# A change to a kernel

A Trainium2 kernel in raw Bass. Each change is traced through the code before it is run; then its result is given, and at the end why.

## The inputs

From the reference program:

~~~python
D_MODEL = 1024
BATCH = 1
SEQ = 1024
DEPTH = 1
CHUNK = 64
Q_BLOCK = 128
EPS = 1e-6
MAX_STREAM_OFFSET = 4096
D_RNN = D_MODEL
LRU_BLOCK_W = 256
LRU_BLOCKS = D_RNN // LRU_BLOCK_W
CONV_W = 4
LRU_C = 8.0
MLA_HEADS = 16
V_HEAD = D_MODEL // MLA_HEADS
QK_NOPE = 64
QK_ROPE = 32
QK_HEAD = QK_NOPE + QK_ROPE
Q_LORA = 768
KV_LORA = 256
ROPE_THETA = 10000.0
N_BRANCH = 2
IN_SPLITS = (D_RNN, D_RNN, Q_LORA, KV_LORA, QK_ROPE, N_BRANCH * D_MODEL)
D_IN = sum(IN_SPLITS)
N_GROUPS = 4
EXPERTS_PER_GROUP = 8
N_EXPERTS = N_GROUPS * EXPERTS_PER_GROUP
TOP_K = 2
D_EXPERT = 256
MOE_BLOCK = 128
D_MIX = D_MODEL
HG_WIDTH = D_MIX // 2
HG_HEADS = 4
HG_DK = HG_WIDTH // HG_HEADS
HG_DV = HG_WIDTH // HG_HEADS
HG_CHUNK = 64
POOL_WIDTH = D_MIX - HG_WIDTH
POOL_WINDOWS = (2, 4, 8, 16)
POOL_GROUPS = len(POOL_WINDOWS)
POOL_CG = POOL_WIDTH // POOL_GROUPS
IN_COLS = 4 * HG_WIDTH + POOL_WIDTH
N_EXPERTS_2 = 64
TOP_K_2 = 8
N_GROUP = 8
TOPK_GROUP = 4
ROUTED_SCALE = 2.5
LN_EPS = 1e-5
def setup_inputs(seed=0):
    out = dict(first_inputs(seed))
    for name, value in second_inputs(seed + 1).items():
        if name != "x":
            out[name + "_2"] = value
    return out
def setup_inputs(seed=0):
    import zlib
    import numpy as np
    out = dict(_drawn_inputs(seed))
    spreads = {}
    factors = {'lru_ba': 8.0,
     'lru_bx': 5.554,
     'q_a_g': 3.809,
     'q_norm_g': 7.464,
     'k_norm_g': 3.047,
     'router_group_b': 4.269,
     'router_expert_b': 3.017,
     'router_bias_2': 2.818}
    for name, (base, spread) in spreads.items():
        noise = np.random.default_rng([zlib.crc32(name.encode()), seed]).standard_normal(out[name].shape)
        drawn = base * np.exp(spread * noise) if base else spread * noise
        out[name] = __import__('jax').numpy.asarray(drawn.astype(out[name].dtype))
    for name, factor in factors.items():
        out[name] = (out[name] * factor).astype(out[name].dtype)
    return out
~~~

## The kernel

This version passes the check below. Parts that the changes do not touch are left out, as marked.

~~~python
from contextlib import ExitStack
import numpy as np
import concourse.bass as bass
from concourse import mybir
F32 = mybir.dt.float32
I32 = mybir.dt.int32
U32 = mybir.dt.uint32
ALU = mybir.AluOpType
ACT = mybir.ActivationFunctionType
AX = mybir.AxisListType.X
P = 128
S = 1024
D = 1024
T = S // P
C = D // P
BANK = 512
# ... lines 17 to 21 left out
HEADS, NOPE, ROPE, VH = 16, 64, 32, 64
QK = NOPE + ROPE
Q_LORA, KV_LORA = 768, 256
ROPE_THETA = 10000.0
E1, GROUPS1, K1 = 32, 4, 2
E2, GROUPS2, K2, TOPG2 = 64, 8, 8, 4
F_EXP = 256
PART = P // 2
# ... lines 30 to 38 left out
def start_at_one(eng, *sems):
    for sem in sems:
        eng.sem_inc(sem, 1)
# ... lines 42 to 50 left out
def phase(nc):
    ctx = ExitStack()
    ns = Names()
    ns.ctx = ctx
# ... lines 55 to 64 left out
    ns.sb = lambda name, shape, dt=F32: ctx.enter_context(nc.sbuf_tensor(f"{name}_{n}", shape, dt))
# ... lines 66 to 74 left out
def begin(nc, A, G, gain_of, dst, mask_d, wcol, wgate):
    ph = phase(nc)
    with ph.ctx:
# ... lines 78 to 128 left out
        def _(pe):
            pe.wait_ge(loaded, 16 * len(VROW))
            pe.wait_ge(made, 4)
            nc.tensor.transpose(vps[:, 0:VROWS], vrow[:], G.ident[0:VROWS, 0:VROWS]).then_inc(vec_t, 1)
# ... lines 133 to 141 left out
        def _(a):
# ... lines 143 to 151 left out
            for to, src in ((G.qg, A["q_norm_g"]), (G.kg, A["k_norm_g"])):
                a.dma_start(to[:], src.to_broadcast([P, src.shape[1]])).then_inc(G.rows_in, 16)
# ... lines 154 to 166 left out
        def _(v):
# ... lines 168 to 181 left out
            for t in range(T):
# ... lines 183 to 190 left out
                d.tensor_scalar(diag[:, t % 2, :], G.ident[:], rstd[:, one], None, ALU.mult).then_inc(diag_ready, 1)
# ... lines 192 to 195 left out
    first, n = VROW[name]
# ... lines 197 to 209 left out
def lru(nc, A, G, spare, sum_d, y_d, wcol, wgate, w_low, ps):
    ph = phase(nc)
# ... lines 212 to 217 left out
    with ph.ctx:
# ... lines 219 to 248 left out
        def _(sp):
            sp.dma_start(w_low, w_in[:, :, 2 * D:2 * D + Q_LORA + KV_LORA + ROPE]).then_inc(G.low_in, 16)
            with sp.Fori(0, NBLK - 1) as b:
                for k in range(3):
                    sp.wait_ge(group_ready, b * GROUPS + k + 1)
                    sp.dma_start(wcol[:, k], w_in[:, :, bass.ds((b + 1) * LRU_W + COL[k], LRU_W)]).then_inc(w_in_sem[k], 16)
                sp.wait_ge(group_ready, b * GROUPS + GROUPS)
                for k, src in enumerate((wa_d, wx_d)):
                    sp.dma_start(wgate[:, k], src[bass.ds(b + 1, 1)].rearrange("o p c n -> p (o c) n")).then_inc(wg_in, 16)
        @block.gpsimd
        def _(pool):
            nc.gpsimd.memset(zero[:], 0.0).then_inc(cleared, 1)
            pool.wait_ge(cleared, 1)
            for rows in spare:
                pool.dma_start(rows[S:S + P, :], zero[:, 0:rows.shape[1]]).then_inc(zero_out, 16)
# ... lines 264 to 266 left out
            pool.wait_ge(zero_out, 16 * (len(spare) + T + 1 + NB1 - S * K1 // P))
# ... lines 268 to 346 left out
        def _(v):
# ... lines 348 to 411 left out
            with v.Fori(0, NBLK) as b:
# ... lines 413 to 453 left out
                d.tensor_tensor(G.ya[:, bass.ds(b * B, B), :], hh[:], gate[:], ALU.mult).then_inc(block_done, 1)
                assert st.n == N_STEPS, st.n
def persistent(nc, ctx):
    G = Names()
    sb = lambda name, shape, dt=F32: ctx.enter_context(nc.sbuf_tensor(name, shape, dt))
    G.h = sb("h", [P, T, D])
    G.vec = sb("vec", [P, VROWS])
    G.ident = sb("ident", [P, P])
    G.ones = sb("ones", [P, P])
    G.tri = sb("tri", [P, P])
    G.iota = sb("iota", [P, P])
    G.tok = sb("tok", [P, T])
    G.qg = sb("qg", [P, QK])
    G.kg = sb("kg", [P, QK])
    G.sin = sb("sin", [P, T, ROPE // 2])
    G.cos = sb("cos", [P, T, ROPE // 2])
    G.decay = sb("decay", [P, C])
    G.posi = sb("posi", [P, T], I32)
    G.y_slot = sb("y_slot", [P, T, K1], I32)
    G.y_share = sb("y_share", [P, T, K1])
    return G
def low_rank(nc, G, pe, acc, w_low, t):
    pe.wait_ge(G.low_in, 16)
    for k in range(3):
        c0, width = k * (Q_LORA // 2), Q_LORA // 2 if k < 2 else KV_LORA + ROPE
# ... lines 479 to 482 left out
def mla_project(nc, A, G, qk_d, v_d, w_low, ps):
    ph = phase(nc)
# ... lines 485 to 487 left out
    HALF_Q = Q_LORA // 2
    KV_W = KV_LORA + ROPE
# ... lines 490 to 492 left out
    TURN = 4
    with ph.ctx:
# ... lines 495 to 503 left out
        stage = ph.sb("stage", [QK, 4, 2 * TURN, P])
# ... lines 505 to 529 left out
        def _(sp):
            sp.dma_start(w_uq[:], A["w_uq"].rearrange("l (c p) n -> p (l c) n", p=P)).then_inc(w_in1, 16)
            sp.dma_start(w_ukv[:], A["w_ukv"].rearrange("l (c p) n -> p (l c) n", p=P)).then_inc(w_in2, 16)
            for t in range(T):
                sp.wait_ge(acc_taken, number["up", t, NQ + NKV - 1] + 1)
                sp.dma_start(v_d[t * P:(t + 1) * P, :], vv[:].rearrange("p h d -> p (h d)")).then_inc(v_out, 16)
                for n in range(TURNS // 2):
                    sp.wait_ge(ht_taken, t * TURNS + 2 * n + 2)
                    s, first = divmod(n * 2 * TURN, HEADS)
                    sp.dma_start(qk_d[s, first:first + 2 * TURN, :, t * P:(t + 1) * P].rearrange("h p t -> p h t"),
                                 stage[:, n]).then_inc(st_out[n], 16)
# ... lines 541 to 544 left out
        def _(pe):
            def low_groups(t):
                for k in range(3):
# ... lines 548 to 551 left out
                    width = HALF_Q if k < 2 else KV_W
# ... lines 553 to 592 left out
            pe.sem_inc(acc_ready, 3)
# ... lines 594 to 602 left out
        def _(a):
            s = nc.scalar
            st = Steps(a, act)
            def take_low(t):
                if t:
                    a.wait_ge(tr_ready, t)
                for k in range(3):
# ... lines 610 to 616 left out
                    width = HALF_Q if k < 2 else KV_LORA
                    s.activation(low[:, c0:c0 + width], acc[:, n % 4, 0:width], ACT.Copy).then_inc(acc_taken, 1)
# ... lines 619 to 725 left out
def attention(nc, A, G, qk_d, v_d, mask_d, w_gate):
    ph = phase(nc)
# ... lines 728 to 743 left out
    with ph.ctx:
# ... lines 745 to 777 left out
        def _(sp):
            def load(head, u):
                sp.dma_start(qk[0:QK, u], qk_h[bass.ds(head, 1)].rearrange("o p s t -> p (o s) t")).then_inc(qk_in[u], 16)
            def load_values(pair, u):
                sp.dma_start(vv[:, u], v_rows[bass.ds(pair, 1)].rearrange("o p t d -> p (o t) d")).then_inc(v_in[u], 16)
# ... lines 783 to 799 left out
        def _(pe):
# ... lines 801 to 810 left out
            def turn_probs(s):
# ... lines 812 to 821 left out
                for b, src in enumerate(blocks):
                    last = nc.tensor.transpose(turn_b[:, b, :], src, G.ident[:])
                last.then_inc(b_ready, 1)
            def values(s):
# ... lines 826 to 834 left out
                for b in range(t + 1):
                    for a, of in ((0, s - 2), (1, s)):
                        rows = slice(a * VH, (a + 1) * VH)
# ... lines 838 to 850 left out
        def _(a):
# ... lines 852 to 856 left out
            def take_out(n):
                p, h = divmod(n, 2)
                a.wait_ge(o_ready, 4 * (n + 1))
                out = G.yb[:, bass.ds(p, 1), :].rearrange("p o (x c) -> p (o x) c", x=4)
# ... lines 861 to 881 left out
        def _(v):
# ... lines 883 to 887 left out
            def scale(s):
                one = slice(s % 8, s % 8 + 1)
# ... lines 890 to 914 left out
def merge(nc, A, G, rows_d, logits, w_gate):
    ph = phase(nc)
    HC = C // 2
    with ph.ctx:
# ... lines 919 to 922 left out
        W_ROUTE = GROUPS1 + E1
# ... lines 924 to 936 left out
        block = ph.ctx.enter_context(nc.Block())
# ... lines 938 to 940 left out
        def _(sp):
# ... lines 942 to 951 left out
            with nc.allow_non_contiguous_dma("small router matrices"):
                for name, n in (("router_group_w", GROUPS1), ("router_expert_w", E1)):
# ... lines 954 to 956 left out
            for t in range(T):
                sp.wait_ge(rows_ready, t + 1)
                sp.dma_start(rows_d[t * P:(t + 1) * P, 0:D], rows[:, t % 2, :]).then_inc(row_out[t % 2], 16)
# ... lines 960 to 962 left out
        def _(pe):
# ... lines 964 to 976 left out
            def turn(t):
# ... lines 978 to 980 left out
                for c in range(C):
                    last = nc.tensor.transpose(tp[:, c, :], rows[:, t % 2, c * P:(c + 1) * P], G.ident[:])
                last.then_inc(turned, 1)
            def route(t):
# ... lines 985 to 987 left out
                for kc in range(C):
                    for half in range(2):
                        at = t * P + half * PART
                        last = nc.tensor.matmul(lps[half * PART:(half + 1) * PART, t, :], G.ya[:, kc, at:at + PART],
# ... lines 992 to 1027 left out
        def _(v):
# ... lines 1029 to 1040 left out
            for t in range(T):
                v.wait_ge(o_ready, t + 1)
                d.tensor_tensor(G.x2[:, t, :], G.x2[:, t, :], ps_o[:, t % 2, :], ALU.add).then_inc(o_taken, 1)
                one = slice(t, t + 1)
# ... lines 1045 to 1064 left out
def load_head(sp, A, G, h, n):
    w_in = A["w_in_2"].rearrange("l (c p) (k h n) -> (l h) p c k n", p=P, h=HG_HEADS, n=P)
    sp.dma_start(G.w_head[:, n], w_in[bass.ds(h, 1), :, :, [1, 0, 2, 3][n], :].rearrange("o p c n -> p (o c) n")
# ... lines 1068 to 1072 left out
def take_sums(nc, A, G, y_d, rows, cols, near):
    ph = phase(nc)
    with ph.ctx:
# ... lines 1076 to 1080 left out
        block = ph.ctx.enter_context(nc.Block())
        @block.gpsimd
        def _(pool):
            for t in range(T):
                for k, (to, came) in enumerate(((near, near_in), (far, far_in))):
                    nc.gpsimd.indirect_dma_start(to[:, t, :], None, y_d, bass.IndirectOffsetOnAxis(
# ... lines 1087 to 1092 left out
        def _(pe):
            for t in range(T):
# ... lines 1095 to 1097 left out
                for c in range(C):
                    last = nc.tensor.transpose(tp[:, t % 2, c, :], rows[:, t, c * P:(c + 1) * P], G.ident[:])
# ... lines 1100 to 1117 left out
def route1(nc, A, G, lg):
    ph = phase(nc)
    PER = E1 // GROUPS1
    with ph.ctx:
        bias = ph.sb("bias", [P, GROUPS1 + E1])
# ... lines 1123 to 1134 left out
        block = ph.ctx.enter_context(nc.Block())
        @block.sync
        def _(sp):
            sp.dma_start(bias[:, 0:GROUPS1], A["router_group_b"].to_broadcast([P, GROUPS1])).then_inc(loaded, 16)
            sp.dma_start(bias[:, GROUPS1:], A["router_expert_b"].to_broadcast([P, E1])).then_inc(loaded, 16)
            for e in range(W_EARLY):
# ... lines 1141 to 1149 left out
        def _(v):
            d = nc.vector
            st = Steps(v, dve)
            W = GROUPS1 + E1
            v.wait_ge(loaded, 32)
            st(d.tensor_tensor(lg, lg, bias[:, None, :].to_broadcast([P, T, W]), ALU.add))
# ... lines 1156 to 1184 left out
            d.tensor_copy(G.e, eidx[:, :, 0:K1]).then_inc(to_sig, 1)
# ... lines 1186 to 1191 left out
            st(d.tensor_tensor(G.w, G.w, pgrp[:, :, None].to_broadcast([P, T, K1]), ALU.mult))
SH_UNITS = [(f, half) for half in range(HALF) for f in range(F_EXP // P)]
# ... lines 1194 to 1208 left out
def shared_silu(nc, G, a, n):
    f, half = SH_UNITS[n]
    a.wait_ge(G.sh_gu_ready, n + 1)
    nc.scalar.activation(G.sh_hid[:, f, half * BANK:(half + 1) * BANK], G.sh_ps[:, n % 2, 0, :], ACT.Silu
# ... lines 1213 to 1218 left out
def shared_out(nc, G, pe, t):
# ... lines 1220 to 1223 left out
    for h in range(HALF):
        for f in range(F_EXP // P):
            last = nc.tensor.matmul(out[:, h * BANK:(h + 1) * BANK], G.sh_hid[:, f, t * P:(t + 1) * P],
                                    G.sh_dn[:, f, h * BANK:(h + 1) * BANK], start=f == 0, stop=f == F_EXP // P - 1)
# ... lines 1228 to 1233 left out
def dispatch(nc, G, K, E, NB, rows_d, sum_d=None, scores=None):
    ph = phase(nc)
    with ph.ctx:
# ... lines 1237 to 1243 left out
        before = room("before", (T + 1) * E).rearrange("p (t e) -> p t e", e=E)
# ... lines 1245 to 1251 left out
        slot_f = ph.sb("slot_f", [P, T, K])
        slot = ph.sb("slot", [P, T, K], I32)
        half_i = ph.sb("half_i", [P, 2, T, K], I32)
        half_f = ph.sb("half_f", [P, 2, T, K])
        lo = room("lo", 2 * K * P).rearrange("p (s k n) -> p s k n", s=2, k=K)
        hi = room("hi", 2 * K * NB).rearrange("p (s k n) -> p s k n", s=2, k=K)
# ... lines 1258 to 1276 left out
        block = ph.ctx.enter_context(nc.Block())
        @block.sync
        def _(sp):
            if scores is None:
                for e in range(W_EARLY, W1):
                    load_expert(sp, G, e, e)
            if scores is not None:
                sp.wait_ge(dense_ready, 1)
                with nc.allow_non_contiguous_dma("weights by row"):
                    sp.dma_start(rows_d[0:S, D:D + E].rearrange("(t p) e -> p t e", p=P), dense[:]).then_inc(dense_out, 16)
# ... lines 1287 to 1292 left out
        def _(pool):
            g = nc.gpsimd
            pool.wait_ge(slots_ready, 1)
            for b in range(2):
                g.tensor_copy(G.idx[:, b:b + 1], G.slot_tok[:, b:b + 1]).then_inc(idx_ready, 1)
            pool.wait_ge(idx_ready, 2)
            if scores is not None:
# ... lines 1300 to 1306 stand in the diff
            if scores is not None:
                shared_unit(nc, G, pe, 1)
            pe.wait_ge(sums_ready, 1)
            for t in range(T):
# ... lines 1311 to 1316 left out
            for a in range(2):
                last = nc.tensor.matmul(row_ps[:, a * P:(a + 1) * P], be[:, a:a + 1], G.ident[:], start=True, stop=True)
            last.then_inc(be_row, 1)
            for t in range(T):
                pe.wait_ge(hot, t + 1)
                pe.wait_ge(scaled, t + 1)
                for k in range(K):
                    for half in range(2):
                        hs = slice(half * PART, (half + 1) * PART)
                        last = nc.tensor.matmul(tok_ps[hs], lo[:, t % 2, k, hs], hi[:, t % 2, k, :],
                                                start=t == 0 and k == 0, stop=t == T - 1 and k == K - 1)
# ... lines 1328 to 1345 left out
        def _(v):
# ... lines 1347 to 1350 left out
            st(d.tensor_scalar(side[:], G.tok[:, 0:1], float(PART), float(S + P), ALU.is_ge, ALU.mult))
# ... lines 1352 to 1354 left out
            if scores is None:
                hots = [dest, before[:, 1:, :]]
                for k in range(K):
# ... lines 1358 to 1382 left out
            st(d.tensor_scalar(cnt[:], cps, float(PART - 1), None, ALU.add))
# ... lines 1384 to 1401 left out
            st(d.scalar_tensor_tensor(out=dest[:], in0=first_b[:, None, :].to_broadcast([P, T, E]),
                                      scalar=float(PART), in1=rank, op0=ALU.mult, op1=ALU.add))
# ... lines 1404 to 1409 left out
            st(d.tensor_scalar(slot_f[:], top[:, :, 0:K], -1.0, None, ALU.add))
# ... lines 1411 to 1419 left out
            iota_b = G.iota[:, None, :].to_broadcast([P, K, P])
            iota_n = G.iota[:, None, 0:NB].to_broadcast([P, K, NB])
            for t in range(T):
# ... lines 1423 to 1426 left out
                st(d.tensor_tensor(lo[:, t % 2], half_f[:, 1, t, :, None].to_broadcast([P, K, P]), iota_b, ALU.is_equal))
                d.tensor_tensor(hi[:, t % 2], half_f[:, 0, t, :, None].to_broadcast([P, K, NB]), iota_n,
# ... lines 1429 to 1450 left out
            else:
# ... lines 1452 to 1456 left out
                for k in range(K):
                    st(d.tensor_tensor(by_slot[:, k, 0], G.w[:, :, 0], late[:, k], ALU.mult))
                    st(d.tensor_tensor(by_slot[:, k, 1], G.w[:, :, 1], late[:, 1 - k], ALU.mult))
                st.join()
# ... lines 1461 to 1467 stand in the diff
                     src[bass.ds(e, 1)].rearrange("o p n -> p (o n)")).then_inc(G.gu_in[slot], 16)
def load_down(sp, G, e, slot):
    sp.dma_start(G.w_dn[:, slot].rearrange("p c n -> p (c n)"),
                 G.wd_v[bass.ds(e, 1)].rearrange("o p n -> p (o n)")).then_inc(G.dn_in[slot], 16)
# ... lines 1472 to 1474 left out
def expert_state(nc, G, W, wg_d, wu_d, wd_d):
    FC = F_EXP // P
    G.gu_in = [nc.alloc_semaphore(f"gu_in{i}_{nc.next_id()}") for i in range(W)]
    G.dn_in = [nc.alloc_semaphore(f"dn_in{i}_{nc.next_id()}") for i in range(W)]
    G.wg_v = wg_d.rearrange("l e (p c) n -> (l e) p (c n)", c=C)
    G.wu_v = wu_d.rearrange("l e (p c) n -> (l e) p (c n)", c=C)
    G.wd_v = wd_d.rearrange("l e (p c) n -> (l e) p (c n)", c=FC)
def experts(nc, G, E, NB, W, rows_d, out_d, loaded, stage, work, by_slot=False, then=()):
    ph = phase(nc)
    FC = F_EXP // P
    with ph.ctx:
        w_gu, w_dn = G.w_gu, G.w_dn
        idx_y = ph.sb("idx_y", [P, 2], I32)
        mark_y = ph.sb("mark_y", [P, 2])
# ... lines 1489 to 1502 stand in the diff
        y_ps = ph.ps("y_ps", [P, D])
        (g_ready, d_ready, g_staged, d_staged, idx_ready, idx_y_ready, x_turned, x_ready, gu_ready,
         silu_done, hid_ready, h_turned, h_ready, y_ready, share_in, share_ready, y_taken, y_out0, y_out1) = ph.sems(
            "g_ready d_ready g_staged d_staged idx_ready idx_y_ready x_turned x_ready gu_ready "
            "silu_done hid_ready h_turned h_ready y_ready share_in share_ready y_taken y_out0 y_out1")
        x_in, y_out = G.xb_in, [y_out0, y_out1]
        PAIRS = (NB + 1) // 2
        block = ph.ctx.enter_context(nc.Block())
# ... lines 1511 to 1521 left out
        def _(sp):
            def landed_gate_up(slot, count):
                sp.wait_ge(G.gu_in[slot], count)
                sp.sem_inc(g_ready, 1)
            def landed_down(slot, count):
                sp.wait_ge(G.dn_in[slot], count)
                sp.sem_inc(d_ready, 1)
            def blocks_to(e):
                at = e - (W - 1)
                return sp.value_load(G.first[0:1, bass.ds(at, 1)], min_val=1, max_val=NB)
            def turn(j, u, first):
                e, base = j * W + (W + u), j * 32
                sp.wait_ge(gu_ready, blocks_to(e))
                load_gate_up(sp, G, e, u)
                if not first:
                    sp.wait_ge(y_ready, 1 + blocks_to(e - 1))
                    load_down(sp, G, e - 1, (u - 1) % W)
                landed_gate_up((u - 1) % W, base + (32 if u == 0 else 64))
                landed_down((u - 2) % W, j * 16 + (16 if u < 2 else 32))
            for e in range(loaded, W):
                load_expert(sp, G, e, e)
            for e in range(W - 1):
                landed_gate_up(e, 32)
                if e < W - 2:
                    landed_down(e, 16)
            rounds, rest = divmod(E - W, W)
            for u in range(W):
                turn(0, u, u == 0)
            with sp.Fori(1, rounds) as j:
                for u in range(W):
# ... lines 1552 to 1554 left out
            sp.wait_ge(y_ready, 1 + blocks_to(E - 1))
            load_down(sp, G, E - 1, (E - 1) % W)
            if then:
                sp.wait_ge(gu_ready, blocks_to(E))
            for place, row in then:
                sp.dma_start(place, row.to_broadcast([P, D])).then_inc(G.ln_in, 16)
            landed_gate_up((E - 1) % W, (E - 1) // W * 32 + 32)
            for e in (E - 2, E - 1):
                landed_down(e % W, e // W * 16 + 16)
        @block.gpsimd
        def _(pool):
            g = nc.gpsimd
            def gather(b, slot):
# ... lines 1568 to 1574 stand in the diff
                for a, to in enumerate((share, share_b)):
                    e = pool.value_load(G.blk_e[0:1, a, bass.ds(b, 1)], min_val=0, max_val=E - 1)
                    last = g.tensor_copy(to[:, slot:slot + 1], xb[:, slot, bass.ds(e + D, 1)])
                last.then_inc(share_in, 1)
            def scatter(b, slot, landed, others):
# ... lines 1580 to 1582 left out
                g.tensor_tensor(idx_y[:, slot:slot + 1], G.slot_tok[:, bass.ds(b, 1)], G.side, ALU.add).then_inc(idx_y_ready, 1)
# ... lines 1584 to 1587 left out
                g.indirect_dma_start(out_d, bass.IndirectOffsetOnAxis(ap=idx_y[:, slot:slot + 1], axis=0),
# ... lines 1589 to 1618 left out
        def _(pe):
            def turn_rows(b, slot, landed):
                pe.wait_ge(x_in[slot], landed)
                for c in range(C):
                    last = nc.tensor.transpose(x_ps[:, c, :], xb[:, slot, c:D:C], G.ident[:])
                last.then_inc(x_turned, 1)
            def step(i, slot, rounds):
# ... lines 1626 to 1647 stand in the diff
                pe.wait_ge(d_ready, e + 1)
                pe.wait_ge(d_staged, i)
                pe.wait_ge(h_ready, i)
                pe.wait_ge(y_taken, 1 + i - 1)
                ws = e % W
                for h in range(D // BANK):
                    cs = slice(h * BANK, (h + 1) * BANK)
                    for c in range(FC):
                        nc.tensor.matmul(y_ps[0:PART, cs], hid_t[:, c, 0:PART],
                                         w_dn[:, bass.ds(ws, 1), c, cs].rearrange("p o n -> p (o n)"),
                                         start=c == 0, stop=c == FC - 1)
                        last = nc.tensor.matmul(y_ps[PART:P, cs], hid_t[:, c, PART:P], st_dn[:, c, cs],
                                                start=c == 0, stop=c == FC - 1)
                last.then_inc(y_ready, 1)
            start_at_one(pe, y_ready)
            turn_rows(0, 0, 16)
# ... lines 1664 to 1680 stand in the diff
                        a.wait_ge(y_out[1 - slot], rounds)
                    if by_slot:
                        s.activation(y[:, 1 - slot, :], y_ps[:], ACT.Copy).then_inc(y_taken, 1)
                        a.wait_ge(y_taken, 1 + i)
                        to = out_d[i * P - P:i * P, :] if isinstance(i, int) else out_d[bass.ds(i * P - P, P), :]
                        a.dma_start(to, y[:, 1 - slot, :]).then_inc(y_out[1 - slot], 16)
                    else:
                        a.wait_ge(share_ready, i)
                        s.activation(y[:, 1 - slot, :], y_ps[:], ACT.Copy,
                                     scale=share[:, 1 - slot:2 - slot]).then_inc(y_taken, 1)
            start_at_one(a, y_taken)
            steps(a, step)
# ... lines 1693 to 1705 stand in the diff
                v.wait_ge(y_ready, b + 1)
# ... lines 1707 to 1729 stand in the diff
    G.w2 = w[:]
    G.w = w[:].rearrange("p (t k) -> p t k", k=K)
    G.side = sb(f"moe_side{E}", [P, 1], I32)[:]
    G.m = sb(f"moe_m{E}", [P, T, E])[:]
# ... lines 1734 to 1740 stand in the diff
    G.used = sb(f"moe_used{E}", [1, 1], I32)[:]
def hgrn(nc, A, G):
    ph = phase(nc)
    LEVELS = P.bit_length() - 1
    N = LEVELS + 1
# ... lines 1746 to 1752 left out
    flat = G.w_gu[:, 0:3].rearrange("p w i c n -> p (w i c n)")
# ... lines 1754 to 1757 left out
    with ph.ctx:
# ... lines 1759 to 1770 left out
        mask_h = ph.sb("mask_h", [P, LEVELS, PART])
        sm = ph.sb("sm", [P, LEVELS, PART])
# ... lines 1773 to 1784 left out
        block = ph.ctx.enter_context(nc.Block())
# ... lines 1786 to 1823 left out
        def _(pe):
            def turn_out(done):
                pe.wait_ge(o_done, done)
                for t in range(T):
                    last = nc.tensor.transpose(u_ps[:, t, :], o[:, t, :], G.ident[:])
                last.then_inc(turned, 1)
            def project(h, n, parts=range(4 * HALF)):
                if 0 in parts:
                    pe.wait_ge(w_in_sem[n], h * 16 + 16)
                    if not (isinstance(h, int) and h == 0 and n == 0):
# ... lines 1834 to 1849 left out
            def scores(h, t):
                cs = slice(t * P, (t + 1) * P)
# ... lines 1852 to 1856 left out
                for n, lev in enumerate([*range(LEVELS - 1), LEVELS]):
                    kk, qq = (qk[:, lev, cs], qk[:, lev, cs]) if lev < LEVELS else (k[:, cs], q[:, cs])
                    for half in range(2):
                        hs = slice(half * PART, (half + 1) * PART)
                        nc.tensor.matmul(big[hs, 1, to + n * PART:to + (n + 1) * PART], kk[:, hs], qq[:, hs],
                                         start=True, stop=True)
                wide = qk[:, LEVELS - 1, cs]
                nc.tensor.matmul(big[0:PART, 1, to + LEVELS * PART:to + N * PART], wide[:, 0:PART], wide[:, PART:P],
                                 start=True, stop=True).then_inc(sc_ps, 1)
            def head(h):
# ... lines 1867 to 1872 left out
                for g in range(2):
                    pe.wait_ge(o_taken, 1 + h * 2)
                    for t in range(g * HT, min((g + 1) * HT, T - 1)):
                        last = nc.tensor.transpose(ko_ps[:, t, :], kd[:, t * P:(t + 1) * P], G.ident[:])
# ... lines 1877 to 1903 left out
        def _(a):
# ... lines 1905 to 1908 left out
            with a.Fori(0, H) as h:
# ... lines 1910 to 1919 left out
                s.activation(q[:], big[:, 1], ACT.Silu).then_inc(proj_taken, 1)
# ... lines 1921 to 1929 left out
                s.activation(gate[:].rearrange("p t n -> p (t n)"), big[:, 1], ACT.Silu).then_inc(proj_taken, 1)
                for g in range(2):
                    a.wait_ge(kt_ready, h * 2 + (g + 1))
                    ts = slice(g * HT, min((g + 1) * HT, T - 1))
                    s.activation(kd_t[:, ts, :], ko_ps[:, ts, :], ACT.Copy).then_inc(kt_taken, 1)
                for g in range(2):
                    a.wait_ge(o_ready, h * T + (g + 1) * HT)
                    ts = slice(g * HT, (g + 1) * HT)
# ... lines 1938 to 1943 left out
        def _(v):
# ... lines 1945 to 1954 left out
            for half in range(2):
                hs = slice(half * PART, (half + 1) * PART)
                hv(d.tensor_copy(mask_h[hs, 0:LEVELS - 1], mask[hs, 0:LEVELS - 1, hs]))
                hv(d.tensor_copy(mask_h[hs, LEVELS - 1], mask[hs, LEVELS, hs]))
            hv(d.memset(sc[PART:P, :, 0:PART], 0.0))
            hv.join()
            v.wait_ge(gain_in, 16)
            def take_out(head, done):
                v.wait_ge(turned, done)
                d.tensor_copy(G.mix[:, bass.ds(head, 1), :].rearrange("p o t -> p (o t)"),
                              u_ps[:].rearrange("p t n -> p (t n)")).then_inc(turn_taken, 1)
            with v.Fori(0, H) as h:
# ... lines 1967 to 1969 left out
                d.tensor_scalar(e[:], k[:], lb1_col[:, bass.ds(h, 1)], lb_col[:, bass.ds(h, 1)], ALU.mult,
# ... lines 1971 to 1991 left out
                for lev in range(LEVELS):
# ... lines 1993 to 1995 left out
                    for by, sl in ((k, slice(0, half)), (q, slice(half, 2 * half))):
# ... lines 1997 to 2001 left out
                for t in range(T):
# ... lines 2003 to 2008 left out
                    d.tensor_copy(sc[0:PART, t % 2, PART:P], big[0:PART, 1, to + LEVELS * PART:to + N * PART]
                                  ).then_inc(wide_taken, 1)
                    d.tensor_tensor(sm[:].rearrange("p n t -> p (n t)"), big[:, 1, to:to + LEVELS * PART],
# ... lines 2012 to 2021 left out
                    d.tensor_reduce(sc[0:PART, t % 2, 0:PART], sm[0:PART].rearrange("p n t -> p t n"), AX,
                                    ALU.add).then_inc(low_ready, 1)
                    d.tensor_reduce(sc[PART:P, t % 2, PART:P], sm[PART:P].rearrange("p n t -> p t n"), AX,
                                    ALU.add).then_inc(sc_ready, 1)
                v.wait_ge(proj_taken, 1 + h * 4 + 4)
                st(d.tensor_tensor(gate[:], gate[:], gain[:, bass.ds(h * P, P)].unsqueeze(1).to_broadcast([P, T, P]), ALU.mult))
# ... lines 2028 to 2039 left out
def pooling(nc, A, G, w_out):
    ph = phase(nc)
# ... lines 2042 to 2044 left out
    with ph.ctx:
# ... lines 2046 to 2054 left out
        block = ph.ctx.enter_context(nc.Block())
# ... lines 2056 to 2059 left out
        def _(pe):
            def mix(g):
# ... lines 2062 to 2066 left out
                for half in range(HALF):
                    hs = slice(half * BANK, (half + 1) * BANK)
                    last = nc.tensor.matmul(p_ps[:, g % 2, hs], G.w_pool[:, g, :], mean[:, g % 2, hs], start=True, stop=True)
                last.then_inc(p_ready, 1)
            for g in range(1, GR):
# ... lines 2072 to 2074 left out
                for half in range(HALF):
                    hs = slice(half * BANK, (half + 1) * BANK)
# ... lines 2077 to 2121 left out
def mix_out(nc, A, G, rows_d, logits, w_out):
    ph = phase(nc)
    with ph.ctx:
        w_route = ph.sb("w_route", [P, C, E2])
# ... lines 2126 to 2133 left out
        lps = ph.ps("lps", [P, T, E2])
# ... lines 2135 to 2138 left out
        block = ph.ctx.enter_context(nc.Block())
        @block.sync
        def _(sp):
# ... lines 2142 to 2145 left out
            for t in range(T):
                sp.wait_ge(rows_ready, t + 1)
                sp.dma_start(rows_d[t * P:(t + 1) * P, 0:D], G.h[:, t, :]).then_inc(stored, 16)
            sp.wait_ge(stored, 16 * T)
        @block.tensor
        def _(pe):
            def turn(t):
# ... lines 2153 to 2155 left out
                for c in range(C):
                    last = nc.tensor.transpose(tp[:, c, :], G.h[:, t, c * P:(c + 1) * P], G.ident[:])
                last.then_inc(turned, 1)
            def route(t):
# ... lines 2160 to 2162 left out
                for kc in range(C):
                    for half in range(2):
                        at = t * P + half * PART
                        last = nc.tensor.matmul(lps[half * PART:(half + 1) * PART, t, :], G.u[:, kc, at:at + PART],
# ... lines 2167 to 2199 left out
        def _(v):
# ... lines 2201 to 2206 left out
            for t in range(T):
                x, one = G.h[:, t, :], slice(t, t + 1)
# ... lines 2209 to 2228 left out
def final_norm(nc, G, ln, other, sum_d, out_d):
    ph = phase(nc)
    FIRST = 4
    gain, bias = ln[:, 0], ln[:, 1]
    with ph.ctx:
# ... lines 2234 to 2241 left out
        block = ph.ctx.enter_context(nc.Block())
# ... lines 2243 to 2276 left out
        def _(v):
# ... lines 2278 to 2289 left out
            for t in range(T):
                x, one = G.h[:, t, :], slice(t, t + 1)
# ... lines 2292 to 2306 left out
def route2(nc, A, G, scores):
    ph = phase(nc)
    PER = E2 // GROUPS2
    with ph.ctx:
        bias = ph.sb("bias", [P, E2])
        sel = ph.sb("sel", [P, T, E2])
        rest = ph.sb("rest", [P, T, E2])
# ... lines 2314 to 2322 left out
        block = ph.ctx.enter_context(nc.Block())
        @block.sync
        def _(sp):
            sp.dma_start(bias[:], A["router_bias_2"].to_broadcast([P, E2])).then_inc(loaded, 16)
            for e in range(W_EARLY):
# ... lines 2328 to 2336 left out
        def _(v):
# ... lines 2338 to 2341 left out
            st(d.tensor_tensor(sel[:], scores, bias[:, None, :].to_broadcast([P, T, E2]), ALU.add))
# ... lines 2343 to 2377 left out
def program(nc, A, out):
    dram = lambda name, shape: nc.dram_tensor(name, shape, F32, kind="Internal").ap()
# ... lines 2380 to 2384 left out
    rows2_d = dram("token_rows_2", [S + P, D + E2])
    sum_d = dram("token_sums", [2 * (S + P), D])
    FC = F_EXP // P
    with ExitStack() as ctx:
        G = persistent(nc, ctx)
        first = G.h
        second = ctx.enter_context(nc.sbuf_tensor("second", [P, T, D], F32))
        G.u, G.ya = second, first
        G.x_in = [nc.alloc_semaphore(f"x_in{t}") for t in range(T)]
        (G.rows_in, G.lru_wg, G.low_in, G.low_ready) = [
            nc.alloc_semaphore(name) for name in ("rows_in", "lru_wg", "low_in", "low_ready")]
        G.lru_w = [nc.alloc_semaphore(f"lru_w{k}") for k in range(3)]
        with ExitStack() as both:
            w_low = both.enter_context(nc.sbuf_tensor("w_low", [P, C, Q_LORA + KV_LORA + ROPE], F32))
            with ExitStack() as front:
                wcol = front.enter_context(nc.sbuf_tensor("wcol", [P, 3, C, LRU_W], F32))
                wgate = front.enter_context(nc.sbuf_tensor("wgate", [P, 2, LRU_W // P, LRU_W], F32))
                begin(nc, A, G, vec(G, "norm_mix_g"), G.u, mask_d, wcol, wgate)
                banks = both.enter_context(nc.psum_tensor("front", [P, 2, LRU_W // P, S], F32))
# ... lines 2404 to 2410 stand in the diff
                G.yb = yb
                G.x2 = second[:]
                G.gate_in = [nc.alloc_semaphore(f"gate_in{i}") for i in range(2)]
                with nc.sbuf_tensor("w_gate", [P, 2, C, D // 4], F32) as w_gate:
                    attention(nc, A, G, qk_d, v_d, mask_d, w_gate)
                    merge(nc, A, G, rows1_d, logits[:], w_gate)
            G.w_gu = moe.enter_context(nc.sbuf_tensor("w_gu_1", [P, W1, 2, C, F_EXP], F32))
            G.w_dn = moe.enter_context(nc.sbuf_tensor("w_dn_1", [P, W1, FC, D], F32))
# ... lines 2419 to 2425 stand in the diff
            G.w_dn = moe.enter_context(nc.sbuf_tensor("w_dn_2", [P, W2, FC, D], F32))
            G.w_gu = moe.enter_context(nc.sbuf_tensor("w_gu_2", [P, W2, 2, C, F_EXP], F32))
            G.mix = G.w_dn[:].rearrange("p w f d -> p (w f d)").rearrange("p (c s) -> p c s", s=S)
            G.w_head = G.w_gu[:, 3].rearrange("p i c n -> p (i c n)").rearrange("p (k c n) -> p k c n", c=C, n=P)
            G.w_head_in = [nc.alloc_semaphore(f"w_head_in{n}") for n in range(4)]
            G.w_pool = G.w_gu[:, 2].rearrange("p i c n -> p (i c n)")[:, 3 * S:3 * S + POOL_W]
            G.w_pool = G.w_pool.rearrange("p (g d) -> p g d", d=P)
            G.w_pool_in, G.proj = [nc.alloc_semaphore(name) for name in ("w_pool_in", "proj")]
            take_sums(nc, A, G, y1_d, G.h, G.u, G.w_dn[:].rearrange("p w f d -> p (w f) d"))
            with nc.psum_tensor("proj_ps", [P, 2, S], F32) as G.proj_ps:
                hgrn(nc, A, G)
# ... lines 2437 to 2443 stand in the diff
            G.sh_hid = G.w_gu[:, 2, 1].rearrange("p c n -> p (c n)").rearrange("p (f s) -> p f s", s=S)
            (G.sh_in, G.sh_gu_ready, G.sh_silu_done, G.sh_hid_ready, G.sh_out_ready, G.sh_added) = [
                nc.alloc_semaphore(name) for name in
                ("sh_in", "sh_gu_ready", "sh_silu_done", "sh_hid_ready", "sh_out_ready", "sh_added")]
            mix_out(nc, A, G, rows2_d, scores[:], w_out)
            with nc.psum_tensor("sh_ps", [P, 2, 2, BANK], F32) as G.sh_ps:
                route2(nc, A, G, scores[:])
                dispatch(nc, G, K2, E2, NB2, rows2_d, sum_d, scores[:])
            ln = G.w_gu[:, E2 % W2, 0].rearrange("p c n -> p (c n)").rearrange("p (i d) -> p i d", d=D)
            G.ln_in = nc.alloc_semaphore("ln_in")
            experts(nc, G, E2, NB2, W2, rows2_d, sum_d, W_EARLY, first[:], second[:], then=[
                    (ln[:, 0], A["ln2_g_2"]), (ln[:, 1], A["ln2_b_2"])])
            final_norm(nc, G, ln, first, sum_d, out.rearrange("b s d -> (b s) d"))
def kernel(**inputs):
# ... lines 2458 to 2461 left out
    for name, value in inputs.items():
        a = np.ascontiguousarray(value)
        arrays[f"in_{name}_dram"] = a
        aps[name] = nc.dram_tensor(f"in_{name}_dram", a.shape, mybir.dt.from_np(a.dtype), kind="ExternalInput").ap()
# ... lines 2466 to 2468 left out
~~~

## The check

Each version is built for the chip and then run in the instruction-level simulator with its race detector on. The run must end, and the outputs must be finite and agree with the reference within bounds. A version can fail by a data race, a semaphore race, a deadlock, NaN or inf, wrong values, a read of memory that it has not written, or a refusal by the build. The simulator fills memory that was never written with NaN and refuses most reads of bytes that still belong to an earlier tile. The race detector takes semaphore waits and drains, with what follows from them, as order. Queue order serves between TensorE's matmuls and transposes, except in the row-tile case below; on another engine it does not order a compute instruction's write after an earlier compute instruction's read, whatever the distance. It also counts as data races, when nothing orders them, two engines on one PSUM bank and 32-partition quadrant, reads included; two matmuls from different row tiles of one tiling mode into one bank and quadrant; and two Pool instructions in which different Q7 cores both read or both write the same 16 partitions, the cores being counted from each operand's start partition. A wait on an engine's compute instruction covers its earlier compute instructions. Most reads of SBUF or PSUM bytes last written under another tensor's name are refused, padding included.

## Change 1, to the kernel above

~~~diff
--- before.py
+++ after.py
@@ -1300,7 +1300,7 @@
                 pool.wait_ge(dense_out, 16)
             g.tensor_tensor(G.mark[:], G.tok[:, 0:2], G.tok[:, 0:2], ALU.add).then_inc(idx_ready, 1)
             for b in range(2):
-                g.indirect_dma_start(G.xb[:, b, 0:rows_d.shape[1]], None, rows_d, bass.IndirectOffsetOnAxis(
+                g.indirect_dma_start(G.xb[:, b, :], None, rows_d, bass.IndirectOffsetOnAxis(
                     ap=G.idx[:, b:b + 1], axis=0)).then_inc(G.xb_in[b], 16)
         @block.tensor
         def _(pe):
@@ -1461,7 +1461,7 @@
                 for k in range(K):
                     st(d.tensor_tensor(G.y_share[:, :, k], by_slot[:, k, 0], by_slot[:, k, 1], ALU.add))
                 st.join()
-W1, W2, W_EARLY = 4, 4, 2
+W1, W2, W_EARLY = 5, 4, 2
 def load_gate_up(sp, G, e, slot):
     for i, src in enumerate((G.wg_v, G.wu_v)):
         sp.dma_start(G.w_gu[:, slot, i].rearrange("p c n -> p (c n)"),
@@ -1489,14 +1489,13 @@
         share = ph.sb("share", [P, 2])
         share_b = ph.sb("share_b", [P, 2])
         xb, idx, mark = G.xb, G.idx, G.mark
-        act_g = ph.sb("act_g", [P, 2, F_EXP])
-        hid = ph.sb("hid", [P, 2, F_EXP])
+        act_g = ph.sb("act_g", [P, F_EXP])
+        hid = ph.sb("hid", [P, F_EXP])
         hid_t = ph.sb("hid_t", [P, FC, P])
-        st_gu = stage.rearrange("p t d -> p (t d)").rearrange("p (s g c n) -> p s g c n", s=2, g=2, c=C)
-        work = work.rearrange("p t d -> p (t d)")
-        st_dn = work[:, 0:FC * D].rearrange("p (c n) -> p c n", c=FC)
-        x_t = work[:, 2 * D:4 * D].rearrange("p (s c n) -> p s c n", s=2, c=C)
-        y = work[:, 4 * D:6 * D].rearrange("p (s n) -> p s n", s=2)
+        st_gu = stage[:, 0:4].rearrange("p t d -> p (t d)").rearrange("p (g c n) -> p g c n", g=2, c=C)
+        st_dn = stage[:, 4:4 + FC]
+        y = stage[:, 6:8]
+        x_t = work[:, 0].rearrange("p (c n) -> p c n", c=C)
         x_ps = ph.ps("x_ps", [P, C, P])
         gu_ps = ph.ps("gu_ps", [P, 2, 2, F_EXP])
         h_ps = ph.ps("h_ps", [P, BANK // P, P])[:, 0:FC, :]
@@ -1568,7 +1567,7 @@
                 g.tensor_copy(idx[:, slot:slot + 1], G.slot_tok[:, bass.ds(b, 1)]).then_inc(idx_ready, 1)
                 pool.wait_ge(idx_ready, 2 * b - 3)
                 g.tensor_tensor(mark[:, slot:slot + 1], G.tok[:, 0:1], G.tok[:, 0:1], ALU.add).then_inc(idx_ready, 1)
-                g.indirect_dma_start(xb[:, slot, 0:rows_d.shape[1]], None, rows_d, bass.IndirectOffsetOnAxis(
+                g.indirect_dma_start(xb[:, slot, :], None, rows_d, bass.IndirectOffsetOnAxis(
                     ap=idx[:, slot:slot + 1], axis=0)).then_inc(x_in[slot], 16)
             def keep_share(b, slot, landed):
                 pool.wait_ge(x_in[slot], landed)
@@ -1626,22 +1625,27 @@
                 first = isinstance(i, int) and i == 0
                 e = pe.value_load(G.blk_e[0:1, 0, bass.ds(i, 1)], min_val=0, max_val=E - 1)
                 pe.wait_ge(g_ready, e + 1)
-                pe.wait_ge(g_staged, i + 1)
+                pe.wait_ge(g_staged, 2 * i + 1)
                 pe.wait_ge(x_ready, i + 1)
                 ws = e % W
                 for c in range(C):
-                    nc.tensor.matmul(gu_ps[0:PART, slot], x_t[:, slot, c, 0:PART],
+                    if c == C // 2:
+                        pe.wait_ge(g_staged, 2 * i + 2)
+                    nc.tensor.matmul(gu_ps[0:PART, slot], x_t[:, c, 0:PART],
                                      w_gu[:, bass.ds(ws, 1), :, c, :].rearrange("p o g n -> p (o g) n"),
                                      start=c == 0, stop=c == C - 1)
-                    last = nc.tensor.matmul(gu_ps[PART:P, slot], x_t[:, slot, c, PART:P], st_gu[:, slot, :, c, :],
+                    last = nc.tensor.matmul(gu_ps[PART:P, slot], x_t[:, c, PART:P], st_gu[:, :, c, :],
                                             start=c == 0, stop=c == C - 1)
                 last.then_inc(gu_ready, 1)
+                if not first:
+                    turn_hidden(i)
                 turn_rows(i + 1, 1 - slot, 16 if first else rounds + 32)
                 if not first:
                     finish(i)
-                pe.wait_ge(hid_ready, i + 1)
+            def turn_hidden(i):
+                pe.wait_ge(hid_ready, i)
                 for c in range(FC):
-                    last = nc.tensor.transpose(h_ps[:, c, :], hid[:, slot, c::FC], G.ident[:])
+                    last = nc.tensor.transpose(h_ps[:, c, :], hid[:, c::FC], G.ident[:])
                 last.then_inc(h_turned, 1)
             def finish(i):
                 e = pe.value_load(G.blk_e[0:1, 0, bass.ds(i - 1, 1)], min_val=0, max_val=E - 1)
@@ -1664,17 +1668,19 @@
             n = steps(pe, step, True)
             pe.wait_ge(gu_ready, n)
             pe.sem_inc(gu_ready, 1)
+            turn_hidden(n)
             pe.wait_ge(x_turned, n + 1)
+            pe.wait_ge(x_ready, n + 1)
             pe.sem_inc(x_turned, 1)
             finish(n)
-            pe.wait_ge(y_ready, n + 1)
-            pe.sem_inc(h_turned, 1)
         @block.scalar
         def _(a):
             s = nc.scalar
             def step(i, slot, rounds):
                 a.wait_ge(gu_ready, i + 1)
-                s.activation(act_g[:, slot, :], gu_ps[:, slot, 0, :], ACT.Silu).then_inc(silu_done, 1)
+                if not (isinstance(i, int) and i == 0):
+                    a.wait_ge(hid_ready, i)
+                s.activation(act_g[:], gu_ps[:, slot, 0, :], ACT.Silu).then_inc(silu_done, 1)
                 if not (isinstance(i, int) and i == 0):
                     a.wait_ge(y_ready, 1 + i)
                     if not (isinstance(i, int) and i <= 2):
@@ -1693,13 +1699,16 @@
         @block.vector
         def _(v):
             d = nc.vector
-            def stage_gate_up(b, slot):
+            def stage_gate_up(b):
                 e = v.value_load(G.blk_e[0:1, 1, bass.ds(b, 1)], min_val=0, max_val=E - 1)
                 v.wait_ge(g_ready, e + 1)
-                if not (isinstance(b, int) and b < 2):
-                    v.wait_ge(gu_ready, b - 1)
-                d.tensor_copy(st_gu[:, slot].rearrange("p g c n -> p (g c n)"),
-                              w_gu[:, bass.ds(e % W, 1)].rearrange("p o g c n -> p (o g c n)")).then_inc(g_staged, 1)
+                if not (isinstance(b, int) and b == 0):
+                    v.wait_ge(gu_ready, b)
+                ws = e % W
+                for h in range(2):
+                    cs = slice(h * (C // 2), (h + 1) * (C // 2))
+                    d.tensor_copy(st_gu[:, :, cs, :],
+                                  w_gu[:, bass.ds(ws, 1), :, cs, :].rearrange("p o g c n -> p (o g) c n")).then_inc(g_staged, 1)
             def stage_down(b):
                 e = v.value_load(G.blk_e[0:1, 1, bass.ds(b, 1)], min_val=0, max_val=E - 1)
                 v.wait_ge(d_ready, e + 1)
@@ -1707,23 +1716,23 @@
                 d.tensor_copy(st_dn.rearrange("p c n -> p (c n)"),
                               w_dn[:, bass.ds(e % W, 1)].rearrange("p o c n -> p (o c n)")).then_inc(d_staged, 1)
             def step(i, slot, rounds):
+                if not (isinstance(i, int) and i == 0):
+                    v.wait_ge(h_turned, i)
+                    d.tensor_copy(hid_t[:], h_ps).then_inc(h_ready, 1)
                 v.wait_ge(silu_done, i + 1)
-                d.tensor_tensor(hid[:, slot, :], act_g[:, slot, :], gu_ps[:, slot, 1, :], ALU.mult).then_inc(hid_ready, 1)
+                d.tensor_tensor(hid[:], act_g[:], gu_ps[:, slot, 1, :], ALU.mult).then_inc(hid_ready, 1)
                 v.wait_ge(x_turned, i + 2)
-                d.tensor_copy(x_t[:, 1 - slot], x_ps[:]).then_inc(x_ready, 1)
-                v.wait_ge(h_turned, i + 1)
-                d.tensor_copy(hid_t[:], h_ps).then_inc(h_ready, 1)
+                d.tensor_copy(x_t, x_ps[:]).then_inc(x_ready, 1)
                 if not by_slot:
                     v.wait_ge(share_in, i + 1)
                     d.tensor_copy(share[PART:P, slot:slot + 1], share_b[PART:P, slot:slot + 1]).then_inc(share_ready, 1)
+                stage_gate_up(i + 1)
                 stage_down(i)
-                stage_gate_up(i + 2, slot)
-            stage_gate_up(0, 0)
+            stage_gate_up(0)
             v.wait_ge(x_turned, 1)
-            d.tensor_copy(x_t[:, 0], x_ps[:]).then_inc(x_ready, 1)
-            stage_gate_up(1, 1)
+            d.tensor_copy(x_t, x_ps[:]).then_inc(x_ready, 1)
             steps(v, step)
-def moe_state(nc, ctx, G, K, E):
+def moe_state(nc, ctx, G, K, E, width):
     sb = lambda name, shape, dt=F32: ctx.enter_context(nc.sbuf_tensor(name, shape, dt))
     G.e = sb(f"moe_e{E}", [P, T, K])[:]
     w = sb(f"moe_w{E}", [P, T * K])
@@ -1734,7 +1743,7 @@
     G.slot_tok = sb(f"moe_slot_tok{E}", [P, P + 4], I32)[:]
     G.blk_e = sb(f"moe_blk_e{E}", [1, 2, P + 2], I32)[:]
     G.first = sb(f"moe_first{E}", [1, E], I32)[:]
-    G.xb = sb(f"moe_xb{E}", [P, 2, D + E])
+    G.xb = sb(f"moe_xb{E}", [P, 2, width])
     G.idx = sb(f"moe_idx{E}", [P, 2], I32)
     G.mark = sb(f"moe_mark{E}", [P, 2])
     G.xb_in = [nc.alloc_semaphore(f"xb_in{i}_{E}") for i in range(2)]
@@ -2404,7 +2413,7 @@
                 lru(nc, A, G, (rows1_d, rows2_d, sum_d), sum_d, y1_d, wcol, wgate, w_low[:], banks)
             mla_project(nc, A, G, qk_d, v_d, w_low[:], banks)
         with ExitStack() as moe:
-            moe_state(nc, moe, G, K1, E1)
+            moe_state(nc, moe, G, K1, E1, D)
             expert_state(nc, G, W1, A["w_gate"], A["w_up"], A["w_down"])
             logits = moe.enter_context(nc.sbuf_tensor("logits_1", [P, T, GROUPS1 + E1], F32))
             with nc.sbuf_tensor("yb", [P, C, S], F32) as yb:
@@ -2419,7 +2428,7 @@
             G.h, G.u = second, first
             route1(nc, A, G, logits[:])
             dispatch(nc, G, K1, E1, NB1, rows1_d)
-            with nc.sbuf_tensor("work_1", [P, 6, D], F32) as work:
+            with nc.sbuf_tensor("work_1", [P, 1, D], F32) as work:
                 experts(nc, G, E1, NB1, W1, rows1_d, y1_d, W1, first[:], work[:], by_slot=True)
         with ExitStack() as moe:
             expert_state(nc, G, W2, A["w_gate_2"], A["w_up_2"], A["w_down_2"])
@@ -2437,7 +2446,7 @@
                 w_out = G.w_gu[:, 0:W_EARLY].rearrange("p w i c n -> p (w i c n)").rearrange("p (c n) -> p c n", n=D)
                 G.w_out_in = nc.alloc_semaphore("w_out_in")
                 pooling(nc, A, G, w_out)
-            moe_state(nc, moe, G, K2, E2)
+            moe_state(nc, moe, G, K2, E2, D + E2)
             scores = moe.enter_context(nc.sbuf_tensor("logits_2", [P, T, E2], F32))
             G.sh_gu = G.w_gu[:, 3]
             G.sh_dn = G.w_gu[:, 2, 0].rearrange("p c n -> p (c n)").rearrange("p (f d) -> p f d", d=D)
~~~

### Trace

1. Hunks in order.
 - Dispatch gather: destination becomes all of `G.xb[:, b, :]`.
 - `W1` 4 to 5.
 - Experts: `act_g`, `hid`, `st_gu`, `x_t` become single; `st_gu` = `stage[:, 0:4]`, `st_dn` = `stage[:, 4:6]`, `y` = `stage[:, 6:8]`, `x_t` = `work[:, 0]`.
 - Pool gather: same width change.
 - PE: two `g_staged` counts per block, `turn_hidden(i)` moved one step later, new tail.
 - Scalar: added `hid_ready` wait.
 - Vector: staging in halves, one block ahead; `hid_t` copy moved to the next step.
 - `moe_state` takes `width`: D, then D + E2. `work_1` shrinks to one row.

2. Shapes. `stage[:, 0:4]` has 4096 elements = 2·8·256. `stage[:, 4:6]` is [P, 2, 1024], `stage[:, 6:8]` holds two y rows, `work[:, 0]` is 8·128. The ranges are disjoint. Each half copy is [P, 2, 4, 256] on both sides, fp32 SBUF, legal on VectorE.

3. Does layer 1 fit? The Trainium skill (SBUF) gives about 208 KiB. Experts phase, 32-byte rounding: `h` and `second` 65536; `w_gu_1` 5·16384 = 81920; `w_dn_1` 40960; `xb` 8192; `work` 4096; `act_g`, `hid`, `hid_t` 3072. Persistent small tensors: at most 512 for `vec` (VROWS is a partition count), 2048, 32, 768, 1024, 32, 32, 64, 64 = 4576. Moe small tensors and logits: 64+64+32+1024+544+1056+128+32+32+32+1152 = 4160. Four tiny tensors 128. Total 212640, so about 200 bytes remain. It closes, narrowly. Dispatch has no `work`: about 7.5 KB remain for its locals; the body of `room` is left out, so its source is unknown.

4. Gather width. The old destination was `0:rows_d.shape[1]` of D + E. Layer 2 has rows of D + E2, matching its width. For layer 1 the shape of `rows1_d` is left out; the old slice and the width D agree if it is D. The column read `e + D` belongs to `keep_share`; the matching share copy on VectorE is under `if not by_slot`.

5. Loader with W=5. `divmod(27, 5)` = 5, rest 2, where the old rest was 0. The tail for `rest` sits in lines left out. Taking turn(5, 0): e=30, slot 0, load 29's down into slot 4; `landed_gate_up(4, 192)`: experts 4, 9, ..., 29 are six loads, 192. Turn(5, 1): e=31, `landed_gate_up(0, 224)`: seven loads. `landed_down(4, 96)`: six. End: slot 1 count 31//5·32+32 = 224, seven loads of experts 1..31. Down of 30: 112 = seven. Counts agree.

6. PE, trip 0: waits `g_staged` 1, `x_ready` 1; at c=4 waits 2; `gu_ready` 1; `turn_rows(1)` gives `x_turned` 2. Vector step 0: silu 1, hid, then `x_turned` 2, x_t copied, `x_ready` 2, `stage_gate_up(1)` after `gu_ready` 1. The x_t overwrite follows block 0's matmuls because the awaited transpose comes after them on PE. st_gu is overwritten after `gu_ready` ≥ b. Both are ordered.

7. Middle trip i=5. PE: gu(5) into slot 1, `hid_ready` 5, transposes block 4, `h_turned` 5, `turn_rows(6)`, `finish(5)` with `h_ready` 5, `d_staged` 5, `y_taken` 5. Vector step 5: `h_turned` 5, hid_t copy gives `h_ready` 5; earlier `stage_down(4)` waited `y_ready` 5, so block 3's y matmuls no longer read hid_t. `hid` is rewritten after `h_turned` 5. Scalar waits `hid_ready` 5 before act_g is rewritten. PE writes gu_ps slot 0 for block 6 after `hid_ready` 5, which covers the silu and multiply of block 4. Each slot is 2 KiB, one bank, so block 6's writes do not meet block 5's reads. h_ps is rewritten by `turn_hidden(5)` after `finish(4)` waited `h_ready` 4. x_ps is rewritten after `x_ready` 6. All close.

8. Can the earlier place of `stage_gate_up(i + 1)`, ahead of `stage_down(i)`, deadlock with the loader? For block b it needs `g_ready` e+1, hence turn e+1: gu_ready ≥ first[e+2−W] and y_ready ≥ 1+first[e+1−W]. While vector waits, gu_ready reaches b and the y of b−1 blocks can finish, since `d_staged` i and `h_ready` i are already given. Before, staging block b at step b−2 after `stage_down(b-2)` permitted the same b and b−1. The condition is unchanged for W2 and looser for W1=5.

9. Tail. PE runs n steps; scalar and vector must run one more, since scalar step n takes y of block n−1. `gu_ready` becomes n+1; scalar needs `hid_ready` n, given by vector step n−1. `turn_hidden(n)` gives `h_turned` n; vector step n copies hid_t and gives `h_ready` n, which `finish(n)` awaits. `x_turned` becomes n+2 after `x_ready` n+1, so the idle x_t write is ordered after the former one. `stage_gate_up(n + 1)` needs `gu_ready` n+1, met. `stage_down(n)` needs `y_ready` n+1, given by `finish(n)`. The removed `h_turned` increment has no remaining vector wait at n+1. No hang.

10. Is the idle staging at step n ordered after the idle staging at step n−1? Both write st_gu on VectorE. PE never consumes `g_staged` 2n+1 or 2n+2, and the waits between them (among them `h_turned` n, `silu_done` n+1, `x_turned` n+2, `gu_ready` n+1) lead back only to vector work before `stage_gate_up(n)`. So only VectorE's own queue stands between two writes. The skill's PSUM page calls that queue strict FIFO, and several vector operations lie between. The check names write after earlier read as unordered; no vector instruction reads st_gu. The skill does not say that two separated writes may swap. This remains a modest risk.

11. New home of `y`. In layer 1 `first` is scratch during experts, as the old full-size `st_gu` used all eight rows of it. `y` is written by the activation before its DMA, and `a.wait_ge(y_out[1 - slot], rounds)` guards reuse. The residual in `second` is untouched by layer 1. In layer 2 `work` is `second`, which the old code also overwrote.

12. Weighing. Shared single buffers are each guarded by a consumer count, and loader counts hold for five slots. The riskiest new access is the single `st_gu` overwrite, closed by `v.wait_ge(gu_ready, b)`. Remaining doubts are SBUF space in dispatch and the tail's write after write. The forecast is a pass.

Verdict before the run: it passes the check (chance of passing: 75 in 100).

### Result

The version failed with a data race.

~~~text
RaceCondition: Single-core race (core 0)
WRITE(h) without proper synchronization with prior op WRITE(h) which is DVE instruction #1234, but this WRITE is only synchronized with DVE instructions through #1233.
Prior Instruction I-9530 : DVE TensorCopy out=[dt.float32@h_set:[[8192, 128], [2048, 2], [1, 1024]]] in=[dt.float32@w_gu_1_set:R[DVE_tmp_9537][[20480, 128], [2048, 2], [1, 1024]]]  update:S[g_staged_7812]++1
Current Instruction I-9609 : DVE TensorCopy out=[dt.float32@h_set:[[8192, 128], [2048, 2], [1, 1024]]] in=[dt.float32@w_gu_1_set:R[DVE_tmp_9616][[20480, 128], [2048, 2], [1, 1024]]]  update:S[g_staged_7812]++1
~~~

## Trying a fix

Step 10 found this. Likely I-9530 is the first half of `stage_gate_up(n)` and I-9609 that of `stage_gate_up(n + 1)`, both into `h`. #1233 then is the `x_t` copy behind `x_ready` n+1, and #1234 needs TensorE's wait on `g_staged` 2n+2 before the last `gu_ready` increment.

~~~diff
--- before.py
+++ after.py
@@ -1667,4 +1667,5 @@
             turn_rows(0, 0, 16)
             n = steps(pe, step, True)
+            pe.wait_ge(g_staged, 2 * n + 2)
             pe.wait_ge(gu_ready, n)
             pe.sem_inc(gu_ready, 1)
~~~

Block b leaves `g_staged` at 2b+2, so the wait covers both halves of `stage_gate_up(n)` before `gu_ready` n+1 releases the next copies. No new cycle appears: that staging needs only `gu_ready` n and its loader count, and `finish(n)` already depended on it through `d_staged` n. The other idle writes have their waits. What remains is layer 2, perhaps not yet run, with left-out Pool waits and a run-time `n` in the product. Chance of passing: 80 in 100.

The patched version passed the check.

The run confirms the missing order: with one wait added, both layers pass. The patched version was not run on a chip. The patch cures the fault and takes back no hunk. For #1234 alone a wait for 2n+1 would be enough; 2n+2 also covers the second half copy. That the vector engine runs a step n rests on the body of `steps`, which is left out; the patch, which acts only after PE's last step, bears it out. `turn_hidden(n)` now also stands behind the staging of block n, which `hid_ready` n does not need. Leaving out the idle `stage_gate_up(n + 1)`, which PE never reads, would be another place to mend.

## Why change 1 failed

The deciding rule is the check's: waits and drains give order, and queue order serves between TensorE's matmuls and transposes, except in the row-tile case, so two VectorE writes to the same bytes need a wait chain or a drain.

The earlier kernel had a wait chain. It staged after `stage_down(i)`, whose `y_ready` wait led back through `finish(n)` and `d_staged` n to the older staging of the same slot.

No run on a chip is shown. The Trainium skill (VectorE: DVE Perf Modes) says that the flush after each op is no data-visibility fence and that a next op that is not held starts earlier, while its PSUM page calls VectorE's queue strict FIFO; neither statement is a wait between the two writes. PE reads neither of these last two stagings, so their order does not reach the block products.

The trace in hindsight. Step 10 found the pair and correctly said the waits "lead back only to vector work before `stage_gate_up(n)`". It then called the pair "a modest risk", treating VectorE's FIFO as if it could count as order. The check's text grants queue order between TensorE's matmuls and transposes, except in the row-tile case, and otherwise takes order from waits and drains. Its remark about a write after an earlier read does not exempt two writes.

Step 9 wrote "`stage_gate_up(n + 1)` needs `gu_ready` n+1, met", testing the value but not what the hand increment had waited for. Step 12 named `v.wait_ge(gu_ready, b)` as the closing line for `st_gu`, as step 6 had done with `gu_ready` ≥ b; that failed at b = n+1 and holds in the patched version, where the hand increment has waited for `g_staged` first. The counts in steps 3 and 5 hold on recount.

To carry over. When a staging buffer loses a slot or its copy moves ahead of another wait, check in the idle tail that each overwrite is still ordered after the earlier write. A hand-made `sem_inc` gives that order only if it comes after a wait that covers the earlier write; another wait chain or a drain serves as well. Under this check the order is needed even when nothing reads the bytes.
